# Modulated GLA and HGRN block with Winograd output projection and RMS norm

A Trainium2 kernel in raw Bass, and a series of changes to it. Each change is traced through the code, then its result is given.

The kernel takes a sequence in blocks of T = 512 tokens, and each block passes through 66 weight slots that cover the input projections, two gated recurrent branches, merge gates, an output projection by seven block products and a final RMS norm. Sync streams weights into the four `w_raw` buffers, scalar and vector split each slot into a high and a low part in a ring of three, and the tensor engine multiplies the parts into six of the eight PSUM banks. The pool engine computes the inverse roots and part of the sums for the output products. Every engine runs its own `body(b, ...)` per block, and absolute semaphore counts `b * self.per + (self.head + n)` order the engines; increments of one engine that it waits for itself order dependent instructions inside that engine. While a block ends, the rows of the next one are already loaded, squared, scaled and split.

## The inputs

The reference program's inputs, by name, type and shape:

~~~text
x: float32 [1, 4096, 1024]
c: float32 [1, 1024]
norm_w: float32 [1, 1024]
ada_w: float32 [1, 1024, 3072]
ada_b: float32 [1, 3072]
w_in: float32 [1, 1024, 5648]
gla_wa2: float32 [1, 16, 256]
gla_ba: float32 [1, 256]
gla_norm_w: float32 [1, 128]
hgrn_gamma: float32 [1, 512]
hgrn_norm_w: float32 [1, 128]
merge_b: float32 [1, 2048]
w_up_gla: float32 [1, 512, 1024]
w_up_hgrn: float32 [1, 512, 1024]
w_out: float32 [1, 1024, 1024]
final_norm_w: float32 [1024]
~~~

## The kernel

This version passes the check below. Parts that the changes do not touch are left out, as marked.

~~~python
import concourse.bass as bass
from concourse import mybir
from contextlib import ExitStack
P = 128
D = 1024
KT = D // P
T = 512
NT = T // P
CHUNK = 64
NC_BLK = T // CHUNK
LR = 16
GKW = 256
GW = GKW + LR
HEADS = 4
EPS = 1e-6
RAW, RING = 4, 3
SLOT_W = 4 * GW
F0, GK0, I0, GV0, GQ0, HQ0, GZ0, HZ0, MG0 = 0, 4, 6, 10, 14, 16, 20, 24, 28
MG_SLOT, UP_SLOT, _s = {}, {}, MG0
for _j in range(KT):
    for _g in range(2):
        MG_SLOT[_s] = (_j, _g)
# ... lines 23 to 29 left out
SLOTS = OUT0 + 14
FEAT = [0, 4, 1, 5, 2, 6, 3, 7]
PRODUCTS = [("m", 0, 0, 0, True), ("m", 1, 0, 1, True), ("m", 1, 1, 2, True), ("s", 1, 1, 1, True),
            ("s", 0, 0, 0, False), ("s", 1, 0, 1, False), ("s", 0, 1, 0, False)]
B11, B21, T4, T1, T2, B22, T3 = 0, 2, 4, 6, 8, 10, 12
PIECES = 14
BANK_READ = {3: 2, 4: 4, 5: 8, 6: 10}
ADDS = {3: [(1, 0, 0, 0, 0), (1, 1, 1, 0, 0)],
# ... lines 38 to 43 left out
ROWS_DONE = (11, 12, 14, 16)
UP_AT = {j: s for s, j in UP_SLOT.items()}
MG_AT = {v: s for s, v in MG_SLOT.items()}
STEP_AT = [GZ0 + i for i in range(8)]
OG_AT = [24, 24, 25, 26, 28, 28, 29, 29]
OT_AT = [28, 28, 28, 28, 29, 29, 30, 30]
XSQ_AT = [42, 42, 45, 46]
XR_AT = 48
X_SCALE_AT = [49, 60, 65, 65]
H_LOW_AT = [50, 61, 65, 65]
assert SLOTS == 66 and SLOTS % RING == 0
RAW_AT = [s % RAW if s < 60 else (s - 60) % 3 for s in range(SLOTS)]
RAW_NTH = [RAW_AT[:s].count(RAW_AT[s]) for s in range(SLOTS)]
RAW_NEXT = [next(n for n in range(s + 1, 2 * SLOTS) if RAW_AT[n % SLOTS] == RAW_AT[s]) for s in range(SLOTS)]
ADA_DVE = [5, 5, 6, 6, 8, 8]
ACT_LINKS, DVE_LINKS = 14, 19
def slot_width(s):
    return SLOT_W if GK0 <= s < I0 else 1024
class Signal:
    def __init__(self, sem, per, head=0):
        self.sem, self.per, self.head = sem, per, head
    def at(self, b, n):
        return b * self.per + (self.head + n)
def build(nc, x, xt, mod_in, cols, rows, w_stream, ada, out):
    fp32, f32r = mybir.dt.float32, mybir.dt.float32r
    ALU, ACT, AX = mybir.AluOpType, mybir.ActivationFunctionType, mybir.AxisListType
    NB = x.shape[0] // T
    ctx = ExitStack()
    with ctx:
# ... lines 73 to 82 left out
        def here():
            return top[0]
        def sem(name):
            return ctx.enter_context(nc.semaphore(name))
        def signal(name, per, head=0):
            return Signal(sem(name), per, head)
# ... lines 89 to 171 left out
        def bank(name):
            return ctx.enter_context(nc.psum_tensor(name, [P, 512], fp32))
        A = [bank(f"A{i}") for i in range(4)]
        F = [bank(f"F{i}") for i in range(2)]
        R = [bank(f"R{i}") for i in range(2)]
        F_BANK = F + A[2:4]
        OUT_BANK = [A[0:2], A[2:4], F]
        O_BANK = {4: F[0], 5: F[1], 6: F[1], 7: R[0]}
        Y_BANK = [F[0], F[1], R[0], R[1]]
        OT_BANK = A + R + A[0:2]
        raw_in = [signal(f"raw_in{r}", RAW_AT.count(r) * 16) for r in range(RAW)]
        pieces = nc.dram_tensor("pieces", [PIECES, P, 1024], fp32, kind="Internal").ap()
# ... lines 184 to 251 left out
        def wait_tile(eng, b, group, t, s):
            if t < 3:
                eng.wait_ge(a_done.sem, a_done.at(b, 3 * group + t + 1))
            else:
                eng.wait_ge(slot_done.sem, slot_done.at(b, s + 1))
        def pair(j, first):
            return gates[:, j - 2, :, :] if first and j >= 2 else xf[:, j % 2, :, :]
        def xy(t):
            return xy_[t // 2][:, t % 2, :]
        block = ctx.enter_context(nc.Block())
        @block.sync
        def _(sp):
            def load_w(s):
                r = RAW_AT[s]
                src = pieces[s - OUT0, :, :] if s >= OUT0 else w_stream[s, :, 0:slot_width(s)]
                sp.dma_start(w_raw[:, r, 0:slot_width(s)], src).then_inc(raw_in[r].sem, 16)
            def load_x(nb, t):
                sp.dma_start(xn[:, t % 2, :],
                             x[bass.ds(nb * T + t * P, P), :]).then_inc(xn_in[t % 2].sem, 16)
            def load_first_x(t):
                sp.dma_start(x_first[:, t, :], x[t * P:(t + 1) * P, :]).then_inc(first_x_in[t], 16)
            def load_pair(nb, j, first=False):
                sp.dma_start(pair(j, first), xt[bass.ds(nb * P, P), j * 2 * T:(j + 1) * 2 * T]
                             .rearrange("p (k n) -> p k n", k=2)).then_inc(
                                 first_xf_in[j] if first else xf_in[j % 2].sem, 16)
            def load_ada(n):
                for half in range(2):
                    ks = slice(4 * half, 4 * half + 4)
                    sp.dma_start(ada_w[n][:, ks, :], ada[n, :, half * 2048:(half + 1) * 2048]
                                 .rearrange("p (k n) -> p k n", k=4)).then_inc(ada_in[n][half], 16)
            def load_row(dst, at, signals=const_in):
                sp.dma_start(dst, rows[0:1, at:at + dst.shape[1]].partition_broadcast(P)
                             .rearrange("p a n -> p (a n)")).then_inc(signals, 16)
            sp.sem_inc(out_stored.sem, 64)
            sp.dma_start(col[:, :], cols[:, :]).then_inc(col_in, 16)
            load_ada(0)
            load_row(row_bc[:, 0, :], 0, gamma_in)
# ... lines 289 to 299 left out
            load_w(3)
            sp.wait_ge(x_sq.sem, x_sq.at(0, 4))
            load_ada(4)
            load_row(gate_bc[:, :], 1792 + 2 * D, gate_b_in)
            load_row(ba_bc, 512)
            load_row(fnw_bc[:, :], 768)
            for t in range(NT):
                sp.dma_start(wa2[32 * t:32 * t + LR, :], mod_in[:, :]).then_inc(const_in, 16)
            def store_out(b, since):
                for t in range(NT):
                    sp.wait_ge(y_ready.sem, y_ready.at(b, since + t + 1))
                    sp.dma_start(out[bass.ds(b * T + (since + t) * P, P), :], xy(t)).then_inc(out_stored.sem, 16)
            def body(b, last, first=False):
                for s in range(SLOTS):
                    if first and s == 0:
                        sp.wait_ge(ada_pe, 4)
                        sp.wait_ge(modT, 4)
                        load_ada(5)
                    if not (last and RAW_NEXT[s] >= SLOTS):
                        sp.wait_ge(w_split.sem, w_split.at(b, s + 1))
                        if RAW_NEXT[s] == OUT0:
                            sp.wait_ge(pieces_out, PIECES * 16)
                        load_w(RAW_NEXT[s] % SLOTS)
                    if s in (39, 40) and not last:
                        load_x(b + 1, s - 39)
                    if s == 45 and not last:
                        for t in (2, 3):
                            sp.wait_ge(x_sq.sem, x_sq.at(b + 1, t - 1))
                            load_x(b + 1, t)
                    if s in (50, 51) and not last:
                        sp.wait_ge(x_sq.sem, x_sq.at(b + 1, s - 47))
                        load_pair(b + 1, s - 50)
                    if s in (54, 64) and not last:
                        sp.wait_ge(h_split.sem, h_split.at(b + 1, s // 10 - 4))
                        load_pair(b + 1, s // 10 - 3)
                    if s in (54, 56):
                        if s == 54:
                            sp.wait_ge(up_used.sem, up_used.at(b, 8))
                        for t in (0, 1) if s == 54 else (2, 3):
                            if s == 56:
                                sp.wait_ge(s_lo_done.sem, s_lo_done.at(b, t - 1))
                            sp.dma_start(xy(t), x[bass.ds(b * T + t * P, P), :]).then_inc(xy_in[t // 2].sem, 16)
                    if s == 3 and not first:
                        store_out(b, -NT)
                if last:
                    store_out(b, 0)
            body(0, False, first=True)
            with sp.Fori(1, NB - 1) as b:
                body(b, False)
            body(NB - 1, True)
            sp.wait_ge(out_stored.sem, out_stored.at(NB, 0))
        @block.gpsimd
        def _(pool):
            links = [0]
            def link(ins):
                links[0] += 1
                ins.then_inc(pool_link, 1)
                pool.wait_ge(pool_link, links[0])
            link(nc.gpsimd.memset(ident[:, :], 0.0))
            link(nc.gpsimd.affine_select(out=ident[:, :], in_=ident[:, :], compare_op=ALU.not_equal, fill=1.0,
# ... lines 360 to 377 left out
            def inverse_root(dst, src, ready):
                k = dst.shape[1]
                nc.gpsimd.tensor_tensor(dst, src, eps_t[:, 0:k], ALU.add).then_inc(pool_pow, 1)
                pw[0] += 1
                pool.wait_ge(pool_pow, pow_base(pw[0]))
                nc.gpsimd.tensor_tensor(dst, dst, mhalf[:, 0:k], ALU.pow).then_inc(ready.sem, 1)
            pow_base = lambda n: n
            def x_tile(nb, t):
                pool.wait_ge(x_sq.sem, x_sq.at(nb, t + 1))
                inverse_root(x_rs[:, t:t + 1], x_ss[:, t:t + 1], x_rstd)
            for t in range(NT):
                x_tile(0, t)
            head = pw[0]
            PER = 8 + 2 * NT
            def out_pieces():
                G = nc.gpsimd.tensor_tensor
                steps, stored = [0], [0]
                def done(ins):
                    steps[0] += 1
                    ins.then_inc(pieces_link, 1)
                    pool.wait_ge(pieces_link, steps[0])
                def store(i, piece):
                    stored[0] += 1
                    pool.dma_start(pieces[piece, :, :], w_b[:, i, :]).then_inc(pieces_out, 16)
# ... lines 402 to 406 left out
                for q in range(2):
# ... lines 408 to 413 left out
                    if q == 0:
                        pool.wait_ge(mg_used.sem, 16)
                    for i, piece in ((0, B11), (2, B21), (3, B22)):
                        gated(i, q)
                        store(i, piece + q)
                    gated(1, q)
                    pool.wait_ge(pieces_out, 16 * stored[0])
                    done(G(w_b[:, 0, :], w_b[:, 1, :], w_b[:, 0, :], ALU.subtract))
                    store(0, T1 + q)
# ... lines 423 to 429 left out
            def m_sums(b, jp):
                G = nc.gpsimd.tensor_tensor
                early, late = slice(0, T // 2), slice(T // 2, T)
                a, c = m_raw[:, 2 * jp, :], m_raw[:, 2 * jp + 1, :]
                pool.wait_ge(m_split.sem, m_split.at(b, 2 * jp + 2))
                G(c[:, late], a[:, late], c[:, late], ALU.add).then_inc(m_link.sem, 1)
                pool.wait_ge(m_link.sem, m_link.at(b, 3 * jp + 1))
                G(a[:, late], a[:, early], a[:, late], ALU.subtract).then_inc(m_link.sem, 1)
                pool.wait_ge(m_link.sem, m_link.at(b, 3 * jp + 2))
                G(a[:, early], c[:, late], a[:, early], ALU.subtract).then_inc(m_link.sem, 1)
                pool.wait_ge(m_link.sem, m_link.at(b, 3 * jp + 3))
                G(c[:, early], c[:, early], a[:, early], ALU.subtract).then_inc(s_sum.sem, 1)
            def body(b, last, first=False):
                nonlocal pow_base
                pw[0] = 0
                pow_base = lambda n: b * PER + (head + n)
                if first:
                    out_pieces()
                for i in range(8):
                    fam, t = divmod(i, 4)
                    pool.wait_ge(ssq_done.sem, ssq_done.at(b, i + 1))
                    inverse_root(rstd[:, fam, 4 * t:4 * t + 4], ssq[:, fam, 4 * t:4 * t + 4], rstd_ready)
                m_sums(b, 0)
                m_sums(b, 1)
                if not last:
                    for t in range(NT):
                        x_tile(b + 1, t)
                m_sums(b, 2)
                for t in range(NT):
                    pool.wait_ge(y_sq.sem, y_sq.at(b, t + 1))
                    inverse_root(y_rs[:, t:t + 1], y_ss[:, t:t + 1], y_rstd)
            body(0, False, first=True)
            with pool.Fori(1, NB - 1) as b:
                body(b, False)
            body(NB - 1, True)
        @block.scalar
        def _(act):
            AF = nc.scalar.activation
            link_at = [None, 0, 0]
            def link(ins):
                link_at[1] += 1
                ins.then_inc(act_link, 1)
                act.wait_ge(act_link, link_at[0] * ACT_LINKS + (link_at[2] + link_at[1])
                            if link_at[0] is not None else link_at[1])
            def split_hi(b, s):
                r = RAW_AT[s]
                act.wait_ge(raw_in[r].sem, raw_in[r].at(b, (RAW_NTH[s] + 1) * 16))
                n = slot_width(s)
                AF(w_hi[:, s % RING, 0:n], w_raw[:, r, 0:n], ACT.Copy).then_inc(w_hi_done.sem, 1)
            def x_square(nb, t, first=False):
                if first:
                    act.wait_ge(first_x_in[t], 16)
                else:
                    act.wait_ge(xn_in[t % 2].sem, xn_in[t % 2].at(nb, (t // 2 + 1) * 16))
                if t:
                    act.wait_ge(x_sq.sem, x_sq.at(nb, t))
                link(AF(h_tmp[:, :, :].rearrange("p a n -> p (a n)"), x_first[:, t, :] if first else xn[:, t % 2, :],
                        ACT.Square, scale=D ** -0.5, accum_out=x_ss[:, t:t + 1]))
                nc.scalar.activation(small[:, 0:1], x_ss[:, t:t + 1], ACT.Copy).then_inc(x_sq.sem, 1)
            def h_high(nb, j, first=False):
                act.wait_ge(x_scaled.sem, x_scaled.at(nb, j + 1))
                for kk in range(2):
                    k = 2 * j + kk
                    last = AF(h_hi[:, k, :], pair(j, first)[:, kk, :], ACT.Identity, bias=s_col[:, k:k + 1])
                last.then_inc(h_hi_done.sem, 1)
# ... lines 495 to 516 left out
            def softplus_abs(buf, signals):
                link(AF(buf, buf, ACT.Abs))
                link(AF(buf, buf, ACT.Exp, scale=-1.0))
                AF(buf, buf, ACT.Ln, bias=1.0).then_inc(signals.sem, 1)
            flat = lambda t: t[:, :, :].rearrange("p t n -> p (t n)")
            def y_square(b, t):
                act.wait_ge(y_add.sem, y_add.at(b, ROWS_DONE[t]))
                link(AF(h_tmp[:, :, :].rearrange("p a n -> p (a n)"), xy(t), ACT.Square, scale=D ** -0.5,
                        accum_out=y_ss[:, t:t + 1]))
                nc.scalar.activation(small[:, 1:2], y_ss[:, t:t + 1], ACT.Copy).then_inc(y_sq.sem, 1)
            def s_high(b, jp):
                if jp < 3:
                    act.wait_ge(s_sum.sem, s_sum.at(b, jp + 1))
                else:
                    act.wait_ge(last_sum.sem, last_sum.at(b, 1))
                two = slice(2 * jp, 2 * jp + 2)
                AF(s_hi[:, two, :].rearrange("p k n -> p (k n)"), m_raw[:, two, :].rearrange("p k n -> p (k n)"),
                   ACT.Copy).then_inc(s_hi_done.sem, 1)
            def body(b, last):
                link_at[0], link_at[1] = b, 0
                for s in range(SLOTS):
# ... lines 538 to 572 left out
                    if s in MG_SLOT:
                        j, g = MG_SLOT[s]
                        if j >= 2 and g == 0:
                            act.wait_ge(m_split.sem, m_split.at(b, j - 1))
                        AF(gates[:, j % 2, g, :], F[g][:, :], ACT.Sigmoid,
                           bias=merge_b[:, g * KT + FEAT[j]:g * KT + FEAT[j] + 1]).then_inc(mg_used.sem, 1)
                    if not (last and s + RING >= SLOTS):
                        split_hi(b if s + RING < SLOTS else b + 1, (s + RING) % SLOTS)
                    if s in UP_SLOT:
                        j = UP_SLOT[s]
                        act.wait_ge(up_used.sem, up_used.at(b, j + 1))
                        AF(m_hi[:, j, :], m_raw[:, j, :], ACT.Copy).then_inc(m_hi_done.sem, 1)
                    for jp, at in ((0, OUT0 - 1), (1, OUT0 - 1), (2, OUT0), (3, OUT0 + 1)):
                        if s == at:
                            s_high(b, jp)
                    if s == OUT0 + 12:
                        for t in (0, 1):
                            y_square(b, t)
                    if s == 4:
                        act.wait_ge(f_copied.sem, f_copied.at(b, 4))
                        link(AF(flat(t1), flat(z_f), ACT.Abs))
                    if s == 5:
# ... lines 595 to 598 left out
                        link(AF(flat(t1), flat(t1), ACT.Abs))
                    if s == 10:
                        link(AF(flat(t1), flat(t1), ACT.Exp, scale=-1.0))
                        AF(flat(t1), flat(t1), ACT.Ln, bias=1.0).then_inc(f_act.sem, 1)
                    if s == 7:
                        act.wait_ge(lrT_done.sem, lrT_done.at(b, 1))
                        act.wait_ge(out_stored.sem, out_stored.at(b, 0))
                        AF(lrT[:, :], R[0][:, 0:P], ACT.Copy).then_inc(lrT_copied.sem, 1)
                    if s == 12:
                        act.wait_ge(log_f_ready.sem, log_f_ready.at(b, 1))
                        AF(flat(lf_hi), flat(z_f), ACT.Copy).then_inc(lf_hi_done.sem, 1)
                    if s == 13:
                        act.wait_ge(log_a_ready.sem, log_a_ready.at(b, 1))
# ... lines 612 to 639 left out
                    for i in range(8):
                        if s == STEP_AT[i] + 1:
                            fam, t = divmod(i, 4)
                            if i == 0:
                                act.wait_ge(out_stored.sem, out_stored.at(b, 0))
                                act.wait_ge(pieces_out, PIECES * 16)
                            act.wait_ge(o_done.sem, o_done.at(b, i + 1))
# ... lines 647 to 668 left out
                    if not last:
                        for t in range(NT):
                            if s == XSQ_AT[t]:
                                if t == 0:
                                    act.wait_ge(ssq_done.sem, ssq_done.at(b, 8))
                                x_square(b + 1, t)
                        for j in range(4):
                            if s == X_SCALE_AT[j]:
                                h_high(b + 1, j)
                    if s == SLOTS - 1:
                        for t in (2, 3):
                            y_square(b, t)
                assert last or link_at[1] == ACT_LINKS, f"ACT_LINKS {link_at[1]}"
            with act.Fori(0, NB - 1) as b:
                body(b, False)
            body(NB - 1, True)
        @block.vector
        def _(dve):
            V = nc.vector
            link_at = [None, 0, 0]
            def link(ins):
                link_at[1] += 1
                ins.then_inc(dve_link, 1)
                dve.wait_ge(dve_link, link_at[0] * DVE_LINKS + (link_at[2] + link_at[1])
                            if link_at[0] is not None else link_at[1])
            def split_lo(b, s):
                dve.wait_ge(w_hi_done.sem, w_hi_done.at(b, s + 1))
                n = slot_width(s)
                V.tensor_tensor(w_lo[:, s % RING, 0:n], w_raw[:, RAW_AT[s], 0:n],
                                w_hi[:, s % RING, 0:n].bitcast(fp32), ALU.subtract).then_inc(w_split.sem, 1)
            def root_diagonals(nb):
                dve.wait_ge(x_rstd.sem, x_rstd.at(nb, NT))
                for t in range(NT):
                    last = V.tensor_scalar(h_tmp[:, t, :], ident[:, :], x_rs[:, t:t + 1], None, ALU.mult)
                last.then_inc(x_diag.sem, 1)
            def x_scale(nb, j, first=False):
                tiles = pair(j, first)
                dve.wait_ge(first_xf_in[j] if first else xf_in[j % 2].sem,
# ... lines 707 to 714 left out
                last.then_inc(x_scaled.sem, 1)
            def h_low(nb, j, first=False):
                dve.wait_ge(h_hi_done.sem, h_hi_done.at(nb, j + 1))
                dve.wait_ge(x_scaled.sem, x_scaled.at(nb, j + 1))
                for kk in range(2):
                    k = 2 * j + kk
                    last = V.scalar_tensor_tensor(out=h_lo[:, k, :], in0=pair(j, first)[:, kk, :],
                                                  scalar=s_col[:, k:k + 1], in1=h_hi[:, k, :].bitcast(fp32),
                                                  op0=ALU.add, op1=ALU.subtract)
                last.then_inc(h_split.sem, 1)
            def ada_partial(n):
                w = ada_w[n]
# ... lines 727 to 738 left out
            def mod_column(n):
                dve.wait_ge(modT, n + 1)
                V.tensor_tensor(s_col[:, 4 * n:4 * n + 4], F[n % 2][:, 0:512:P], ada_b[:, 4 * n:4 * n + 4],
                                ALU.add).then_inc(mod_col, 1)
# ... lines 743 to 748 left out
            dve.wait_ge(gamma_in, 16)
            V.tensor_tensor(c2, c1, c1, ALU.subtract).then_inc(dve_pre, 1)
            ada_partial(1)
            dve.wait_ge(act_pre, 2)
# ... lines 753 to 756 left out
            link(V.tensor_scalar(c3, c1, -1.0, 1.0, ALU.mult, ALU.add))
            V.tensor_scalar(c1, c1, 1e-30, float(2 ** 50), ALU.max, ALU.mult).then_inc(dve_pre, 1)
            mod_column(0)
            ada_partial(2)
# ... lines 761 to 767 left out
            link(V.tensor_scalar(a_col[:, :], s_col[:, KT:2 * KT], 1.0, None, ALU.add))
            V.tensor_tensor(a_col[:, :], a_col[:, :], norm_w, ALU.mult).then_inc(mod_ready, 1)
            dve.wait_ge(mod_ready, 1)
            V.memset(small[:, 7:8], 0.0).then_inc(y_add.sem, 16)
            x_scale(0, 0, first=True)
            split_lo(0, 0)
# ... lines 774 to 789 left out
            def gate_column(n):
                if n == 0:
                    dve.wait_ge(gate_b_in, 16)
                dve.wait_ge(ada_pe, n + 5)
                cols_ = slice(n * 512, (n + 1) * 512)
                V.tensor_tensor(gate_bc[:, cols_], F[n][:, :], gate_bc[:, cols_], ALU.add).then_inc(mg_used.sem, 8)
            def over_tiles(row, n):
                return row.unsqueeze(1).broadcast_to([P, NT, n])
            def body(b, last, first=False):
                link_at[0], link_at[1] = b, 0
                for s in range(SLOTS):
                    if s in (GZ0 + 3, HZ0 + 3):
                        fam = (s - GZ0) // 4
                        for t in range(NT):
                            dve.wait_ge(z_sig.sem, z_sig.at(b, 4 * fam + t + 1))
                            V.tensor_tensor(v_g[:, t, :], A[t][:, :], v_g[:, t, :],
                                            ALU.mult).then_inc(z_used.sem, 1)
                    dve.wait_ge(slot_done.sem, slot_done.at(b, s + 1))
                    if HQ0 <= s < GZ0:
                        n = s - HQ0
                        dve.wait_ge(hq_sig.sem, hq_sig.at(b, n + 1))
                        V.scalar_tensor_tensor(out=q_h[:, n, :], in0=F[n % 2][:, :], scalar=float(P) ** -0.5,
                                               in1=gates[:, 0, n % 2, :], op0=ALU.mult,
                                               op1=ALU.mult).then_inc(hq_used.sem, 1)
                    if s in UP_SLOT:
                        j = UP_SLOT[s]
                        dve.wait_ge(mg_used.sem, mg_used.at(b, 2 * j + 2))
                        for g in range(2):
                            ins = V.tensor_tensor(gates[:, j % 2, g, :], gates[:, j % 2, g, :],
                                                  A[2 * (j % 2) + g][:, :], ALU.mult)
                            if g:
                                link(ins)
                        V.tensor_tensor(m_raw[:, j, :], gates[:, j % 2, 0, :], gates[:, j % 2, 1, :],
                                        ALU.add).then_inc(up_used.sem, 1)
                    if not (last and s + RING >= SLOTS):
                        split_lo(b if s + RING < SLOTS else b + 1, (s + RING) % SLOTS)
                    if first and s in (1, 3):
                        gate_partial(s // 2)
                    if first and s in (5, 7):
                        gate_column(s // 7)
                    if s in UP_SLOT:
                        dve.wait_ge(m_hi_done.sem, m_hi_done.at(b, j + 1))
                        V.tensor_tensor(m_lo[:, j, :], m_raw[:, j, :], m_hi[:, j, :].bitcast(fp32),
                                        ALU.subtract).then_inc(m_split.sem, 1)
                    if s == OUT0 - 1:
                        dve.wait_ge(m_split.sem, m_split.at(b, 8))
                        early, late = slice(0, T // 2), slice(T // 2, T)
                        one_, two_ = m_raw[:, 6, :], m_raw[:, 7, :]
                        for n, (to, x0, x1, op) in enumerate((
                                (two_[:, late], one_[:, late], two_[:, late], ALU.add),
                                (one_[:, late], one_[:, early], one_[:, late], ALU.subtract),
                                (one_[:, early], two_[:, late], one_[:, early], ALU.subtract))):
                            V.tensor_tensor(to, x0, x1, op).then_inc(sum_link.sem, 1)
                            dve.wait_ge(sum_link.sem, sum_link.at(b, n + 1))
                        V.tensor_tensor(two_[:, early], two_[:, early], one_[:, early],
                                        ALU.subtract).then_inc(last_sum.sem, 1)
                    for jp, at in ((0, OUT0), (1, OUT0), (2, OUT0 + 1), (3, OUT0 + 2)):
                        if s == at:
                            two = slice(2 * jp, 2 * jp + 2)
                            dve.wait_ge(s_hi_done.sem, s_hi_done.at(b, jp + 1))
                            V.tensor_tensor(s_lo[:, two, :], m_raw[:, two, :], s_hi[:, two, :].bitcast(fp32),
                                            ALU.subtract).then_inc(s_lo_done.sem, 1)
                    if s - OUT0 in ADDS:
                        i = s - OUT0
                        if i in (3, 6):
                            dve.wait_ge(xy_in[i // 6].sem, xy_in[i // 6].at(b, 32))
                        for pair_, tt, t, half, behind in ADDS[i]:
                            if behind:
                                dve.wait_ge(y_add.sem, y_add.at(b, behind))
                            tile = xy(t)[:, half * 512:half * 512 + 512]
                            V.tensor_tensor(tile, tile, OUT_BANK[pair_][tt][:, :], ALU.add).then_inc(y_add.sem, 1)
                    if s == 6:
                        dve.wait_ge(f_act.sem, f_act.at(b, 1))
                        V.scalar_tensor_tensor(out=pk[:, :, :], in0=z_f[:, :, :], scalar=0.0, in1=t1[:, :, :],
                                               op0=ALU.max, op1=ALU.add)
                        link(V.scalar_tensor_tensor(out=z_f[:, :, :], in0=z_f[:, :, :], scalar=0.0,
                                                    in1=t1[:, :, :], op0=ALU.min, op1=ALU.subtract))
                    if s == 7:
                        link(V.tensor_tensor(z_f[:, :, :], z_f[:, :, :], over_tiles(c2, 512), ALU.add))
                    if s == 8:
                        V.tensor_tensor(t1[:, :, :], z_f[:, :, :], over_tiles(c1, 512),
                                        ALU.subtract).then_inc(f_dve.sem, 1)
                        link(V.tensor_tensor(z_f[:, :, :], z_f[:, :, :], over_tiles(c1, 512), ALU.max))
                    if s == 11:
                        dve.wait_ge(f_act.sem, f_act.at(b, 2))
                        V.tensor_tensor(z_f[:, :, :], z_f[:, :, :], t1[:, :, :],
                                        ALU.add).then_inc(log_f_ready.sem, 1)
                    if s == 12:
                        dve.wait_ge(lf_hi_done.sem, lf_hi_done.at(b, 1))
                        V.tensor_tensor(lf_lo[:, :, :], z_f[:, :, :], lf_hi[:, :, :].bitcast(fp32),
                                        ALU.subtract).then_inc(lf_split.sem, 1)
                    if s == 13:
                        dve.wait_ge(la_hi_done.sem, la_hi_done.at(b, 1))
                        V.tensor_tensor(la_lo[:, :, :], y_g[:, :, :], la_hi[:, :, :].bitcast(fp32),
                                        ALU.subtract).then_inc(la_split.sem, 1)
                    if s == 9:
                        dve.wait_ge(y_done.sem, y_done.at(b, 1))
# ... lines 887 to 889 left out
                    if s == 12:
                        dve.wait_ge(g_act.sem, g_act.at(b, 1))
                        V.scalar_tensor_tensor(out=y_g[:, :, :], in0=y_g[:, :, :], scalar=0.0, in1=t3[:, :, :],
                                               op0=ALU.min, op1=ALU.subtract).then_inc(log_a_ready.sem, 1)
                    if s in (14, 15):
                        for t in (0, 1) if s == 14 else (2, 3):
                            dve.wait_ge(grev_h_done.sem, grev_h_done.at(b, t + 1))
                            dve.wait_ge(a_h_exp.sem, a_h_exp.at(b, t + 1))
                            V.scalar_tensor_tensor(out=pk[:, t, :], in0=R[t % 2][:, :], scalar=keep[:, 0:1],
                                                   in1=pk[:, t, :], op0=ALU.mult,
                                                   op1=ALU.subtract).then_inc(grev_h_used.sem, 1)
                    if s == 17:
                        dve.wait_ge(kexp_g.sem, kexp_g.at(b, 2))
                        V.tensor_tensor(gk[:, :, :], gk[:, :, :], kexp[:, :, :],
                                        ALU.mult).then_inc(kdec_g_ready.sem, 1)
                    if s == 18:
                        dve.wait_ge(kexp_h.sem, kexp_h.at(b, 1))
# ... lines 907 to 936 left out
                    for i in range(8):
                        if s == STEP_AT[i] + 1:
                            fam, t = divmod(i, 4)
                            dve.wait_ge(o_sq.sem, o_sq.at(b, i + 1))
                            V.tensor_reduce(out=ssq[:, fam, 4 * t:4 * t + 4], in_=h_tmp[:, 0:4, :],
                                            axis=AX.X, op=ALU.add).then_inc(ssq_done.sem, 1)
                    for i in range(8):
                        fam, t = divmod(i, 4)
                        o_tile = o_tm[:, t, fam * 512:(fam + 1) * 512]
                        if s == STEP_AT[i] + 2:
                            dve.wait_ge(rstd_ready.sem, rstd_ready.at(b, i + 1))
                            heads = o_tile.rearrange("p (h n) -> p h n", h=HEADS)
                            V.tensor_tensor(heads, heads, rstd[:, fam, 4 * t:4 * t + 4].unsqueeze(2)
                                            .broadcast_to([P, HEADS, P]), ALU.mult).then_inc(o_scaled.sem, 1)
                        if s == OG_AT[i]:
                            dve.wait_ge(o_scaled.sem, o_scaled.at(b, i + 1))
                            dve.wait_ge(z_used.sem, z_used.at(b, i + 1))
                            V.tensor_tensor(o_tile, o_tile, v_g[:, t, :], ALU.mult).then_inc(og_ready.sem, 1)
                    for i in range(8):
                        if s == OT_AT[i]:
# ... lines 957 to 959 left out
                            V.scalar_tensor_tensor(
# ... lines 961 to 963 left out
                                in1=o_hi[:, 4 * fam:4 * fam + 4, frames].bitcast(fp32),
                                op0=ALU.mult, op1=ALU.subtract).then_inc(o_split.sem, 1)
                    if not last:
                        if s == XR_AT - 1:
                            root_diagonals(b + 1)
                        for j in range(4):
                            if s == X_SCALE_AT[j]:
                                x_scale(b + 1, j)
                        for j in range(4):
                            if s == H_LOW_AT[j]:
                                h_low(b + 1, j)
                    if s == SLOTS - 1:
                        for t in range(NT):
                            dve.wait_ge(y_rstd.sem, y_rstd.at(b, t + 1))
                            V.scalar_tensor_tensor(out=xy(t), in0=xy(t), scalar=y_rs[:, t:t + 1],
                                                   in1=fnw_bc[:, :], op0=ALU.mult,
                                                   op1=ALU.mult).then_inc(y_ready.sem, 1)
                assert last or link_at[1] == DVE_LINKS, f"DVE_LINKS {link_at[1]}"
            body(0, False, first=True)
            with dve.Fori(1, NB - 1) as b:
                body(b, False)
            body(NB - 1, True)
        @block.tensor
        def _(pe):
            mm, tr = nc.tensor.matmul, nc.tensor.transpose
            ADA_BANK = A + F
            def root_rows(nb):
                pe.wait_ge(x_diag.sem, x_diag.at(nb, 1))
                mm(R[0][:, :], one[:, :].broadcast_to([P, P]), h_tmp[:, 0:NT, :].rearrange("p t n -> p (t n)"),
                   start=True, stop=True).then_inc(xr_done.sem, 1)
            def modulation(n):
                if ADA_DVE[n] < KT:
                    pe.wait_ge(ada_in[n][1], 16)
                for k in range(ADA_DVE[n], KT):
                    mm(ADA_BANK[n][:, :], c_act[:, k:k + 1].broadcast_to([P, P]), ada_w[n][:, k, :],
                       start=(k == ADA_DVE[n]), stop=False)
                pe.wait_ge(ada_sum, n + 1)
                mm(ADA_BANK[n][:, :], one[:, :].broadcast_to([P, P]), ada_w[n][:, 0, :],
                   start=(ADA_DVE[n] == KT), stop=True).then_inc(ada_pe, 1)
            def mod_transpose(n):
                pe.wait_ge(mod_copied, n + 1)
# ... lines 1005 to 1021 left out
            PASSES = ((0, 0), (0, 1), (1, 0))
            h_, w_, o_, m_, s_ = (h_hi, h_lo), (w_hi, w_lo), (o_hi, o_lo), (m_hi, m_lo), (s_hi, s_lo)
            def token_major(b, s, part, parts, k_per, width, src, free, free_n=(1, 2, 3, 4), banks=A):
                if s < GK0:
                    pe.wait_ge(h_split.sem, h_split.at(b, s + 1))
                for t in range(NT):
                    if part == 0:
                        if s == GK0 and t < 2:
                            pe.wait_ge(y_add.sem, y_add.at(b, 0))
                        else:
                            pe.wait_ge(free.sem, free.at(b, free_n[t]))
# ... lines 1033 to 1183 left out
            def hosted(b, s, last_block):
                if s == 6:
                    pe.wait_ge(gk_copied.sem, gk_copied.at(b, 4))
                    tr(R[0][:, 0:P], lr[:, :, :].rearrange("p t n -> p (t n)"), ident[:, :]).then_inc(lrT_done.sem, 1)
                if s == 8:
                    pe.wait_ge(lrT_copied.sem, lrT_copied.at(b, 1))
                    pe.wait_ge(mg_used.sem, mg_used.at(b, 0))
                    for t in range(NT):
                        rows_ = slice(32 * t, 32 * t + LR)
                        last = mm(Y_BANK[t][:, 0:GKW], lrT[rows_, :], wa2[rows_, :], start=True, stop=True)
                    last.then_inc(y_done.sem, 1)
                if s in (14, 15):
                    if s == 14:
                        pe.wait_ge(lf_split.sem, lf_split.at(b, 1))
                        pe.wait_ge(y_added.sem, y_added.at(b, 1))
                    for t in (0, 1) if s == 14 else (2, 3):
                        if t >= 2:
                            pe.wait_ge(grev_h_used.sem, grev_h_used.at(b, t - 1))
                        mm(R[t % 2][:, :], tri[:, 0, :], lf_hi[:, t, :], start=True, stop=False)
                        mm(R[t % 2][:, :], tri[:, 0, :], lf_lo[:, t, :], start=False,
                           stop=True).then_inc(grev_h_done.sem, 1)
                if s == 16:
                    pe.wait_ge(grev_h_used.sem, grev_h_used.at(b, 4))
                    pe.wait_ge(la_split.sem, la_split.at(b, 1))
                    for t in range(NT):
                        dst = R[t // 2][:, (t % 2) * GKW:(t % 2 + 1) * GKW]
                        mm(dst, tri[:, 1, :], la_hi[:, t, :], start=True, stop=False)
                        last = mm(dst, tri[:, 1, :], la_lo[:, t, :], start=False, stop=True)
                    last.then_inc(grev_g_done.sem, 1)
                if s == 19:
                    for i in range(6):
                        last = tr(R[0][:, i * NC_BLK:(i + 1) * NC_BLK], a_rows[:, i * P:(i + 1) * P],
                                  ident[0:NC_BLK, 0:NC_BLK])
                    last.then_inc(aT_done.sem, 1)
                for i in range(8):
                    if s == STEP_AT[i] + 1:
                        outputs(b, i)
                for i in range(8):
                    if s == STEP_AT[i]:
                        increments(b, i)
                for i in range(8):
                    if s == OT_AT[i]:
                        o_transpose(b, i)
                if not last_block and s == XR_AT:
                    root_rows(b + 1)
            def body(b, last, first=False):
                for s in range(SLOTS):
                    slot(b, s)
                    if first and s == 4:
                        pe.wait_ge(f_copied.sem, f_copied.at(b, 4))
                    if first and s in (4, 6):
                        modulation(4 + s // 6)
                    hosted(b, s, last)
            body(0, False, first=True)
            with pe.Fori(1, NB - 1) as b:
                body(b, False)
            body(NB - 1, True)
def layout(np, inp):
    x = np.ascontiguousarray(inp["x"])
    n = x.shape[1]
    w = inp["w_in"][0]
    at, part = 0, {}
    for name, width in (("gq", 256), ("gk", 256), ("gv", 512), ("gz", 512), ("lr", 16), ("hq", 512),
                        ("hf", 512), ("hi", 512), ("hz", 512), ("mg", 2048)):
        part[name] = w[:, at:at + width]
        at += width
    stream = np.zeros((OUT0 + 8, P, SLOT_W), w.dtype)
    def put(s, m):
        k = m.shape[0] // P
        stream[s, :, 0:k * m.shape[1]] = m.reshape(k, P, -1).transpose(1, 0, 2).reshape(P, -1)
    for s0, m, parts in ((F0, part["hf"], 4), (GK0, np.concatenate([part["gk"], part["lr"]], 1), 2),
                         (I0, part["hi"], 4), (GV0, part["gv"], 4), (GZ0, part["gz"], 4),
                         (HZ0, part["hz"], 4), (OUT0, inp["w_out"][0][:, 0:512], 4),
                         (OUT0 + 4, inp["w_out"][0][:, 512:1024], 4)):
        for i in range(parts):
            put(s0 + i, m[i * (D // parts):(i + 1) * (D // parts)])
    for i in range(2):
        put(GQ0 + i, part["gq"][:, i * P:(i + 1) * P])
    for i in range(4):
        put(HQ0 + i, part["hq"][:, i * P:(i + 1) * P])
    for s, (j, g) in MG_SLOT.items():
        put(s, part["mg"][:, g * D + FEAT[j] * P:g * D + (FEAT[j] + 1) * P])
    up = np.concatenate([inp["w_up_gla"][0], inp["w_up_hgrn"][0]], 0)
    for s, j in UP_SLOT.items():
        put(s, up[:, FEAT[j] * P:(FEAT[j] + 1) * P])
    def as_cols(v):
        return v.reshape(-1, P).T
    cols = np.concatenate([as_cols(inp["c"][0]), as_cols(inp["norm_w"][0]), as_cols(inp["merge_b"][0]),
                           as_cols(inp["gla_norm_w"][0]), as_cols(inp["hgrn_norm_w"][0]),
                           as_cols(inp["ada_b"][0][0:2 * D])], 1)
    rows = np.concatenate([inp["hgrn_gamma"][0], inp["gla_ba"][0], inp["final_norm_w"], inp["ada_b"][0]])[None]
    ada = inp["ada_w"][0].reshape(KT, P, 6, 512).transpose(2, 1, 0, 3).reshape(6, P, KT * 512)
    xt = x.reshape(n // T, T, KT, P).transpose(0, 3, 2, 1).reshape(n // T * P, KT * T)
    return {"x": x.reshape(n, D), "xt": xt, "wa2": inp["gla_wa2"][0], "cols": cols, "rows": rows,
            "w_stream": stream, "ada": ada}
def kernel(**inputs):
# ... lines 1280 to 1285 left out
    for name, a in layout(np, inp).items():
        a = np.ascontiguousarray(a)
        arrays[f"in_{name}"] = a
        aps[name] = nc.dram_tensor(f"in_{name}", a.shape, mybir.dt.from_np(a.dtype), kind="ExternalInput").ap()
    out = nc.dram_tensor("result", list(aps["x"].shape), mybir.dt.float32, kind="ExternalOutput").ap()
# ... lines 1291 to 1294 left out
~~~

## The check

Each version is built for the chip and then run in the instruction-level simulator with its race detector on. The run must end, and the outputs must be finite and agree with the reference within bounds. A version can fail by a data race (a PSUM bank conflict among them), a semaphore race, a deadlock, NaN or inf, wrong values, a read of memory that it has not written, or a refusal by the build. The simulator fills memory that was never written with NaN and refuses most reads of bytes that still belong to an earlier tile.

## Change 1, to the kernel above

This one passes the check and is taken as given; some later changes start from it.

~~~diff
--- before.py
+++ after.py
@@ -679,9 +679,8 @@
                         for t in (2, 3):
                             y_square(b, t)
                 assert last or link_at[1] == ACT_LINKS, f"ACT_LINKS {link_at[1]}"
-            with act.Fori(0, NB - 1) as b:
-                body(b, False)
-            body(NB - 1, True)
+            for b in range(NB):
+                body(b, b == NB - 1)
         @block.vector
         def _(dve):
             V = nc.vector
@@ -793,6 +792,19 @@
                 dve.wait_ge(ada_pe, n + 5)
                 cols_ = slice(n * 512, (n + 1) * 512)
                 V.tensor_tensor(gate_bc[:, cols_], F[n][:, :], gate_bc[:, cols_], ALU.add).then_inc(mg_used.sem, 8)
+            def final_scale(b, n):
+                t = n % NT
+                dve.wait_ge(y_rstd.sem, y_rstd.at(b, n + 1))
+                V.scalar_tensor_tensor(out=xy(t), in0=xy(t), scalar=y_rs[:, t:t + 1], in1=fnw_bc[:, :],
+                                       op0=ALU.mult, op1=ALU.mult).then_inc(y_ready.sem, 1)
+            def bank_adds(b, i):
+                if i in (3, 6):
+                    dve.wait_ge(xy_in[i // 6].sem, xy_in[i // 6].at(b, 32))
+                for pair_, tt, t, half, behind in ADDS[i]:
+                    if behind:
+                        dve.wait_ge(y_add.sem, y_add.at(b, behind))
+                    tile = xy(t)[:, half * 512:half * 512 + 512]
+                    V.tensor_tensor(tile, tile, OUT_BANK[pair_][tt][:, :], ALU.add).then_inc(y_add.sem, 1)
             def over_tiles(row, n):
                 return row.unsqueeze(1).broadcast_to([P, NT, n])
             def body(b, last, first=False):
~~~

## Change 2, to the kernel above

~~~diff
--- before.py
+++ after.py
@@ -832,7 +832,6 @@
                         V.tensor_tensor(m_lo[:, j, :], m_raw[:, j, :], m_hi[:, j, :].bitcast(fp32),
                                         ALU.subtract).then_inc(m_split.sem, 1)
                     if s == OUT0 - 1:
-                        dve.wait_ge(m_split.sem, m_split.at(b, 8))
                         early, late = slice(0, T // 2), slice(T // 2, T)
                         one_, two_ = m_raw[:, 6, :], m_raw[:, 7, :]
                         for n, (to, x0, x1, op) in enumerate((
~~~

The change removes the vector engine's wait on `m_split` ahead of the in-place sums over `m_raw[:, 6, :]` and `m_raw[:, 7, :]` at slot `OUT0 - 1`. Two things are to be checked: whether the `m_lo` subtraction has finished reading `m_raw[:, 7, :]` before `two_[:, late]` is overwritten, and whether the writes of `m_raw` counted by `up_used` are complete before the sums read them.

`assert SLOTS == 66` makes `OUT0` 52. The up step of j = 7 waits for `mg_used.at(b, 2 * j + 2)`, all sixteen gates, so it closes the slots from 28 on, at 51. There the subtraction into `m_lo[:, j, :]` reads all 512 columns of `m_raw[:, 7, :]` and raises `m_split` when it completes. The next vector instruction is the first sum, which writes `two_[:, late]`, columns 256 to 511 of those. The last wait ahead of both is `m_hi_done.at(b, j + 1)`, raised by scalar before the subtraction starts. `sum_link` is first waited for after the first sum. Nothing orders the write behind the read. The Trainium skill's VectorE page draws the next op's issue behind the last input consumed, but adds that a next op that is not held starts earlier; the race detector asks for a completion.

Each add into `m_raw` raises `up_used`. Scalar waits for that count before it copies `m_hi`, and vector waits for `m_hi_done`, so the values the sums read are complete. The unordered overwrite of `m_raw[:, 7, :]` remains, a data race.

Verdict: it fails with a data race.

Result: the version failed with a data race.

~~~text
RaceCondition: Single-core race (core 0)
WRITE(m_raw_84) without proper synchronization with prior op READ(m_raw_84) which is DVE instruction #285, but this WRITE is only synchronized with DVE instructions through #283.
Prior Instruction I-3275 : DVE TensorTensor wait:S[m_hi_done]>=8 out=[dt.float32r@m_lo_66_set+3584:[[4096, 128], [1, 512]]] in=[dt.float32@m_raw_84_set+3584:[[4096, 128], [1, 512]], dt.float32@m_hi_65_set+3584:[[4096, 128], [1, 512]]] op=AluOpType.subtract  update:S[m_split]++1
Current Instruction I-3276 : DVE TensorTensor out=[dt.float32@m_raw_84_set+3840:[[4096, 128], [1, 256]]] in=[dt.float32@m_raw_84_set+3328:[[4096, 128], [1, 256]], dt.float32@m_raw_84_set+3840:[[4096, 128], [1, 256]]] op=AluOpType.add  update:S[sum_link]++1
~~~

## Change 3, on top of change 1

This one passes the check and is taken as given; a later change starts from it.

~~~diff
--- before.py
+++ after.py
@@ -47,12 +47,13 @@
 STEP_AT = [GZ0 + i for i in range(8)]
 OG_AT = [24, 24, 25, 26, 28, 28, 29, 29]
 OT_AT = [28, 28, 28, 28, 29, 29, 30, 30]
-XSQ_AT = [42, 42, 45, 46]
+XSQ_AT = [40, 40, 43, 44]
 XR_AT = 48
 X_SCALE_AT = [49, 60, 65, 65]
-H_LOW_AT = [50, 61, 65, 65]
+H_HIGH_AT = [49, 61, 65, 65]
+H_LOW_AT = [50, 62, 65, 65]
 assert SLOTS == 66 and SLOTS % RING == 0
-RAW_AT = [s % RAW if s < 60 else (s - 60) % 3 for s in range(SLOTS)]
+RAW_AT = [s % RAW if s < 20 else (s - 20) % 3 if s < 26 else (s - 26) % RAW for s in range(SLOTS)]
 RAW_NTH = [RAW_AT[:s].count(RAW_AT[s]) for s in range(SLOTS)]
 RAW_NEXT = [next(n for n in range(s + 1, 2 * SLOTS) if RAW_AT[n % SLOTS] == RAW_AT[s]) for s in range(SLOTS)]
 ADA_DVE = [5, 5, 6, 6, 8, 8]
@@ -320,9 +321,9 @@
                         if RAW_NEXT[s] == OUT0:
                             sp.wait_ge(pieces_out, PIECES * 16)
                         load_w(RAW_NEXT[s] % SLOTS)
-                    if s in (39, 40) and not last:
-                        load_x(b + 1, s - 39)
-                    if s == 45 and not last:
+                    if s in (37, 38) and not last:
+                        load_x(b + 1, s - 37)
+                    if s == 43 and not last:
                         for t in (2, 3):
                             sp.wait_ge(x_sq.sem, x_sq.at(b + 1, t - 1))
                             load_x(b + 1, t)
@@ -458,10 +459,8 @@
                 for t in range(NT):
                     pool.wait_ge(y_sq.sem, y_sq.at(b, t + 1))
                     inverse_root(y_rs[:, t:t + 1], y_ss[:, t:t + 1], y_rstd)
-            body(0, False, first=True)
-            with pool.Fori(1, NB - 1) as b:
-                body(b, False)
-            body(NB - 1, True)
+            for b in range(NB):
+                body(b, b == NB - 1, first=(b == 0))
         @block.scalar
         def _(act):
             AF = nc.scalar.activation
@@ -673,7 +672,7 @@
                                     act.wait_ge(ssq_done.sem, ssq_done.at(b, 8))
                                 x_square(b + 1, t)
                         for j in range(4):
-                            if s == X_SCALE_AT[j]:
+                            if s == H_HIGH_AT[j]:
                                 h_high(b + 1, j)
                     if s == SLOTS - 1:
                         for t in (2, 3):
@@ -833,6 +832,8 @@
                                 link(ins)
                         V.tensor_tensor(m_raw[:, j, :], gates[:, j % 2, 0, :], gates[:, j % 2, 1, :],
                                         ALU.add).then_inc(up_used.sem, 1)
+                    if s == SLOTS - 1:
+                        bank_adds(b, s - OUT0)
                     if not (last and s + RING >= SLOTS):
                         split_lo(b if s + RING < SLOTS else b + 1, (s + RING) % SLOTS)
                     if first and s in (1, 3):
@@ -861,15 +862,8 @@
                             dve.wait_ge(s_hi_done.sem, s_hi_done.at(b, jp + 1))
                             V.tensor_tensor(s_lo[:, two, :], m_raw[:, two, :], s_hi[:, two, :].bitcast(fp32),
                                             ALU.subtract).then_inc(s_lo_done.sem, 1)
-                    if s - OUT0 in ADDS:
-                        i = s - OUT0
-                        if i in (3, 6):
-                            dve.wait_ge(xy_in[i // 6].sem, xy_in[i // 6].at(b, 32))
-                        for pair_, tt, t, half, behind in ADDS[i]:
-                            if behind:
-                                dve.wait_ge(y_add.sem, y_add.at(b, behind))
-                            tile = xy(t)[:, half * 512:half * 512 + 512]
-                            V.tensor_tensor(tile, tile, OUT_BANK[pair_][tt][:, :], ALU.add).then_inc(y_add.sem, 1)
+                    if s - OUT0 in ADDS and s < SLOTS - 1:
+                        bank_adds(b, s - OUT0)
                     if s == 6:
                         dve.wait_ge(f_act.sem, f_act.at(b, 1))
                         V.scalar_tensor_tensor(out=pk[:, :, :], in0=z_f[:, :, :], scalar=0.0, in1=t1[:, :, :],
~~~

## Change 4, on top of change 3

~~~diff
--- before.py
+++ after.py
@@ -330,9 +330,10 @@
                     if s in (50, 51) and not last:
                         sp.wait_ge(x_sq.sem, x_sq.at(b + 1, s - 47))
                         load_pair(b + 1, s - 50)
-                    if s in (54, 64) and not last:
-                        sp.wait_ge(h_split.sem, h_split.at(b + 1, s // 10 - 4))
-                        load_pair(b + 1, s // 10 - 3)
+                    if s in (54, 65) and not last:
+                        n = 1 if s == 54 else 2
+                        sp.wait_ge(h_split.sem, h_split.at(b + 1, n))
+                        load_pair(b + 1, n + 1)
                     if s in (54, 56):
                         if s == 54:
                             sp.wait_ge(up_used.sem, up_used.at(b, 8))
@@ -344,10 +345,8 @@
                         store_out(b, -NT)
                 if last:
                     store_out(b, 0)
-            body(0, False, first=True)
-            with sp.Fori(1, NB - 1) as b:
-                body(b, False)
-            body(NB - 1, True)
+            for b in range(NB):
+                body(b, b == NB - 1, first=(b == 0))
             sp.wait_ge(out_stored.sem, out_stored.at(NB, 0))
         @block.gpsimd
         def _(pool):
@@ -672,14 +671,15 @@
                                     act.wait_ge(ssq_done.sem, ssq_done.at(b, 8))
                                 x_square(b + 1, t)
                         for j in range(4):
-                            if s == H_HIGH_AT[j]:
+                            if s == X_SCALE_AT[j]:
                                 h_high(b + 1, j)
                     if s == SLOTS - 1:
                         for t in (2, 3):
                             y_square(b, t)
                 assert last or link_at[1] == ACT_LINKS, f"ACT_LINKS {link_at[1]}"
-            for b in range(NB):
-                body(b, b == NB - 1)
+            with act.Fori(0, NB - 1) as b:
+                body(b, False)
+            body(NB - 1, True)
         @block.vector
         def _(dve):
             V = nc.vector
@@ -978,17 +978,15 @@
                         for j in range(4):
                             if s == H_LOW_AT[j]:
                                 h_low(b + 1, j)
-                    if s == SLOTS - 1:
-                        for t in range(NT):
-                            dve.wait_ge(y_rstd.sem, y_rstd.at(b, t + 1))
-                            V.scalar_tensor_tensor(out=xy(t), in0=xy(t), scalar=y_rs[:, t:t + 1],
-                                                   in1=fnw_bc[:, :], op0=ALU.mult,
-                                                   op1=ALU.mult).then_inc(y_ready.sem, 1)
+                    if s in (1, 2) and not first:
+                        for t in (0, 1) if s == 1 else (2, 3):
+                            final_scale(b, t - NT)
+                if last:
+                    for t in range(NT):
+                        final_scale(b, t)
                 assert last or link_at[1] == DVE_LINKS, f"DVE_LINKS {link_at[1]}"
-            body(0, False, first=True)
-            with dve.Fori(1, NB - 1) as b:
-                body(b, False)
-            body(NB - 1, True)
+            for b in range(NB):
+                body(b, b == NB - 1, first=(b == 0))
         @block.tensor
         def _(pe):
             mm, tr = nc.tensor.matmul, nc.tensor.transpose
@@ -1240,10 +1238,8 @@
                     if first and s in (4, 6):
                         modulation(4 + s // 6)
                     hosted(b, s, last)
-            body(0, False, first=True)
-            with pe.Fori(1, NB - 1) as b:
-                body(b, False)
-            body(NB - 1, True)
+            for b in range(NB):
+                body(b, b == NB - 1, first=(b == 0))
 def layout(np, inp):
     x = np.ascontiguousarray(inp["x"])
     n = x.shape[1]
~~~

The change defers `final_scale` into the next block, moves one `load_pair` to slot 65, returns `h_high` to `X_SCALE_AT` and scalar to `Fori`, and unrolls sync, vector and tensor. Two things are to be checked: whether `final_scale(b, t - NT)` finds the previous block's `xy` and `y_rs` behind its `y_rstd` wait, and whether `load_pair`, `x_scale`, `h_high` and `h_low` share `xf` without overlap or wait cycle.

`final_scale(b, t - NT)` sets n = t - 4, so `n % NT` is t and `y_rstd.at(b, n + 1)` lies four below block b's own target. `y_rstd` rises four times a block: the wait names the previous block, behind its `y_sq` and so behind the adds and squares of `xy(t)`. Scalar waits at slot 7 for `out_stored.at(b, 0)`, whose stores waited for `y_ready`. The reload of `xy` needs `up_used.at(b, 8)` and the next `y_rs` needs block b's `y_sq`, both behind later scalar work. Both values still stand at slots 1 and 2.

Pairs 0 and 2 share `xf[:, 0]`, pairs 1 and 3 `xf[:, 1]`. In each pair `x_scaled` leads to `h_high`, `h_hi_done` to `h_low`, and `h_low` raises `h_split`. Pair 2 is loaded behind count 1, pair 3 behind count 2, raised at vector slots 50 and 62. `h_high` of pair 1 at slot 60 follows scalar's `split_hi` of slot 63, the one vector needs before `x_scale` there. At slot 65 both `x_scale` calls precede both `h_low` calls. There is no overlap and no circle.

Verdict: it passes the check.

Result: the version passed the check.

## Change 5, on top of change 1

~~~diff
--- before.py
+++ after.py
@@ -329,9 +329,10 @@
                     if s in (50, 51) and not last:
                         sp.wait_ge(x_sq.sem, x_sq.at(b + 1, s - 47))
                         load_pair(b + 1, s - 50)
-                    if s in (54, 64) and not last:
-                        sp.wait_ge(h_split.sem, h_split.at(b + 1, s // 10 - 4))
-                        load_pair(b + 1, s // 10 - 3)
+                    if s in (54, 65) and not last:
+                        n = 1 if s == 54 else 2
+                        sp.wait_ge(h_split.sem, h_split.at(b + 1, n))
+                        load_pair(b + 1, n + 1)
                     if s in (54, 56):
                         if s == 54:
                             sp.wait_ge(up_used.sem, up_used.at(b, 8))
@@ -343,10 +344,8 @@
                         store_out(b, -NT)
                 if last:
                     store_out(b, 0)
-            body(0, False, first=True)
-            with sp.Fori(1, NB - 1) as b:
-                body(b, False)
-            body(NB - 1, True)
+            for b in range(NB):
+                body(b, b == NB - 1, first=(b == 0))
             sp.wait_ge(out_stored.sem, out_stored.at(NB, 0))
         @block.gpsimd
         def _(pool):
@@ -679,8 +678,9 @@
                         for t in (2, 3):
                             y_square(b, t)
                 assert last or link_at[1] == ACT_LINKS, f"ACT_LINKS {link_at[1]}"
-            for b in range(NB):
-                body(b, b == NB - 1)
+            with act.Fori(0, NB - 1) as b:
+                body(b, False)
+            body(NB - 1, True)
         @block.vector
         def _(dve):
             V = nc.vector
@@ -844,7 +844,6 @@
                         V.tensor_tensor(m_lo[:, j, :], m_raw[:, j, :], m_hi[:, j, :].bitcast(fp32),
                                         ALU.subtract).then_inc(m_split.sem, 1)
                     if s == OUT0 - 1:
-                        dve.wait_ge(m_split.sem, m_split.at(b, 8))
                         early, late = slice(0, T // 2), slice(T // 2, T)
                         one_, two_ = m_raw[:, 6, :], m_raw[:, 7, :]
                         for n, (to, x0, x1, op) in enumerate((
@@ -984,17 +983,15 @@
                         for j in range(4):
                             if s == H_LOW_AT[j]:
                                 h_low(b + 1, j)
-                    if s == SLOTS - 1:
-                        for t in range(NT):
-                            dve.wait_ge(y_rstd.sem, y_rstd.at(b, t + 1))
-                            V.scalar_tensor_tensor(out=xy(t), in0=xy(t), scalar=y_rs[:, t:t + 1],
-                                                   in1=fnw_bc[:, :], op0=ALU.mult,
-                                                   op1=ALU.mult).then_inc(y_ready.sem, 1)
+                    if s in (1, 2) and not first:
+                        for t in (0, 1) if s == 1 else (2, 3):
+                            final_scale(b, t - NT)
+                if last:
+                    for t in range(NT):
+                        final_scale(b, t)
                 assert last or link_at[1] == DVE_LINKS, f"DVE_LINKS {link_at[1]}"
-            body(0, False, first=True)
-            with dve.Fori(1, NB - 1) as b:
-                body(b, False)
-            body(NB - 1, True)
+            for b in range(NB):
+                body(b, b == NB - 1, first=(b == 0))
         @block.tensor
         def _(pe):
             mm, tr = nc.tensor.matmul, nc.tensor.transpose
@@ -1246,10 +1243,8 @@
                     if first and s in (4, 6):
                         modulation(4 + s // 6)
                     hosted(b, s, last)
-            body(0, False, first=True)
-            with pe.Fori(1, NB - 1) as b:
-                body(b, False)
-            body(NB - 1, True)
+            for b in range(NB):
+                body(b, b == NB - 1, first=(b == 0))
 def layout(np, inp):
     x = np.ascontiguousarray(inp["x"])
     n = x.shape[1]
~~~

The change drops the `m_split` wait before the vector sums, defers `final_scale` to the next block, moves one `load_pair`, restores scalar's `Fori`, and unrolls sync, vector and tensor. Two things are to be checked: whether the `m_lo` read of `m_raw[:, 7, :]` is ordered before the sums overwrite it, and whether deferred `final_scale` meets the previous block's `y_rstd` count, `xy` and `y_rs`.

`OUT0` is 52, and the up step of j = 7 needs all sixteen gates through `mg_used.at(b, 2 * j + 2)`, so it stands at slot 51, `OUT0 - 1`. Vector waits for `m_hi_done.at(b, j + 1)`, then issues the `m_lo` subtraction, which reads columns 0 to 511 of `m_raw[:, 7, :]` and raises `m_split` on completion. The first sum follows at once and writes `two_[:, late]`, columns 256 to 511 of that tile. `m_hi_done` was raised before the subtraction started, and `sum_link` counts only sums. The write has no order behind the read. The VectorE page of the Trainium skill draws the next op's issue after the last input is consumed, but adds that a next op that is not held starts earlier; the race detector wants a completion.

`final_scale(b, t - NT)` has n = t - 4, so its `y_rstd` target lies four lower, the previous block's, behind the squares of `xy(t)`. `y_rs` is written again only after block b's `y_sq`, and scalar reaches that behind `out_stored.at(b, 0)`. This place holds; block 0 already meets the unordered write at slot 51.

Verdict: it fails with a data race.

Result: the version failed with a data race.

~~~text
RaceCondition: Single-core race (core 0)
WRITE(m_raw_84) without proper synchronization with prior op READ(m_raw_84) which is DVE instruction #285, but this WRITE is only synchronized with DVE instructions through #283.
Prior Instruction I-3826 : DVE TensorTensor wait:S[m_hi_done]>=8 out=[dt.float32r@m_lo_66_set+3584:[[4096, 128], [1, 512]]] in=[dt.float32@m_raw_84_set+3584:[[4096, 128], [1, 512]], dt.float32@m_hi_65_set+3584:[[4096, 128], [1, 512]]] op=AluOpType.subtract  update:S[m_split]++1
Current Instruction I-3827 : DVE TensorTensor out=[dt.float32@m_raw_84_set+3840:[[4096, 128], [1, 256]]] in=[dt.float32@m_raw_84_set+3328:[[4096, 128], [1, 256]], dt.float32@m_raw_84_set+3840:[[4096, 128], [1, 256]]] op=AluOpType.add  update:S[sum_link]++1
~~~
